# A change to a kernel

A Trainium2 kernel in Tile. Each change is traced through the code before it is run; then its result is given, and at the end why.

## The inputs

From the reference program:

~~~python
D_MODEL = 1024
BATCH = 1
SEQ = 512
DEPTH = 2
GRID_W = 64
CTX_LEN = 256
FOUR_GROUPS = 4
FOUR_GC = D_MODEL // 8
FOUR_WIDTH = FOUR_GROUPS * FOUR_GC
NA_HEADS = 8
NA_HEAD_DIM = D_MODEL // 16
NA_WIDTH = NA_HEADS * NA_HEAD_DIM
NA_WIN_ROWS = 8
NA_WIN_COLS = 16
POOL_SIZES = (2, 4, 8, 16)
POOL_GC = D_MODEL // len(POOL_SIZES)
MLP_HIDDEN = 4 * D_MODEL
N_MOD = 6
RMS_EPS = 1e-6
N_EVEN = (DEPTH + 1) // 2
N_ODD = DEPTH // 2
DEPTH_2 = 1
MEM_LEN = 256
HEAD_DIM = 64
NSA_HEADS = D_MODEL // 128
NSA_KV_HEADS = NSA_HEADS // 4
NSA_GROUP = NSA_HEADS // NSA_KV_HEADS
NSA_WIDTH = NSA_HEADS * HEAD_DIM
NSA_KV_WIDTH = NSA_KV_HEADS * HEAD_DIM
CMP_BLOCK = 32
CMP_STRIDE = 16
CMP_HIDDEN = 2 * HEAD_DIM
SLC_BLOCK = 64
N_SELECT = 8
WINDOW = 256
NSA_QBLOCK = SLC_BLOCK
GLA_HEADS = 4
GLA_DK = 64
GLA_DV = 128
GLA_KEY_WIDTH = GLA_HEADS * GLA_DK
GLA_VAL_WIDTH = GLA_HEADS * GLA_DV
GLA_GATE_RANK = 16
GLA_TAU = 16.0
GLA_CHUNK = 64
XATTN_HEADS = 4
XATTN_HEAD_DIM = 128
def setup_inputs(seed=0):
    out = dict(first_inputs(seed))
    for name, value in second_inputs(seed + 1).items():
        if name != "x":
            out[name + "_2"] = value
    return out
def setup_inputs(seed=0):
    import zlib
    import numpy as np
    out = dict(_drawn_inputs(seed))
    spreads = {}
    factors = {'norm1_g': 5.687,
     'q_norm_g': 8.0,
     'k_norm_g': 8.0,
     'rpb': 8.0,
     'ln_mix_g_2': 7.952,
     'nsa_gate_b_2': 8.0,
     'cmp_pos_k_2': 8.0,
     'cmp_w1_k_2': 6.755,
     'cmp_w2_k_2': 6.883,
     'cmp_pos_v_2': 7.015,
     'gla_b_alpha_2': 4.514,
     'gla_norm_g_2': 8.0,
     'ln_x_g_2': 8.0,
     'ln_mem_g_2': 8.0,
     'ln_ffn_g_2': 20.102,
     'conv_b_2': 26.399,
     'ln_final_g_2': 7.958}
    for name, (base, spread) in spreads.items():
        noise = np.random.default_rng([zlib.crc32(name.encode()), seed]).standard_normal(out[name].shape)
        drawn = base * np.exp(spread * noise) if base else spread * noise
        out[name] = __import__('jax').numpy.asarray(drawn.astype(out[name].dtype))
    for name, factor in factors.items():
        out[name] = (out[name] * factor).astype(out[name].dtype)
    return out
~~~

## The kernel

This version passes the check below. Parts that the changes do not touch are left out, as marked.

~~~python
import numpy as np
import concourse.bass as bass
import concourse.bacc as bacc
import concourse.tile as tile
from concourse import mybir
from concourse.bass_utils import run_bass_kernel_spmd
F32 = mybir.dt.float32
F32R = mybir.dt.float32r
I32 = mybir.dt.int32
AF = mybir.ActivationFunctionType
OP = mybir.AluOpType
AX = mybir.AxisListType
P = 128
T = 512
D = 1024
KT = D // P
EPS = 1e-6
MASKED = -1e30
PAGES = 54
# ... lines 20 to 25 stand in the diff
def _chunks(w, width):
    k, n = w.shape
    return np.ascontiguousarray(
        w.reshape(k // P, P, n // width, width).transpose(2, 1, 0, 3)).reshape(n // width, P, -1)
class _Vec:
    def __init__(self):
        self.at, self.n = {}, 0
    def add(self, name, n):
        self.at[name] = (self.n, n)
# ... lines 35 to 45 left out
    half = np.arange(P) // 64
    block = (half[:, None] == half[None, :]) / 64.0
    small = np.concatenate([ident, block], axis=1)
# ... lines 49 to 59 left out
    for j, first, n in ((1, 0, 3), (0, 0, 2), (3, 2, 2)):
# ... lines 61 to 80 left out
    reset = np.ones((P, T), f)
# ... lines 82 to 90 left out
def _layout(x, c, ctx, c_ctx, w_mod, b_mod, norm1_g, norm2_g, w_in_even, w_four, q_norm_g, k_norm_g,
# ... lines 92 to 117 left out
    at = np.cumsum([0, 512, 768, 24, 256, 256, 512, 512, 16, 2048])
    qa, kv, ga, qb, kb, vb, rb, al, mg = [w[:, at[i]:at[i + 1]] for i in range(9)]
    order = [0, 4, 1, 5, 2, 6, 3, 7]
    qa = qa.reshape(D, 8, 64)[:, order].reshape(D, 512)
    kc, vc, ks, vs, kw, vw = [kv[:, i * P:(i + 1) * P] for i in range(6)]
    merge = mg.reshape(D, 2, KT, P).transpose(0, 2, 1, 3).reshape(D, 2048)
    qk = [m[:, i * P:(i + 1) * P] for i in range(2) for m in (qb, kb)]
    a["w_in2"] = _chunks(cat([kc, vc, ks, kw, qa] + qk + [rb, merge], axis=1), 256)
    tm = [cat([vs, vw, ga, al, vb[:, :P]], axis=1), vb[:, P:]]
    for i, m in enumerate(tm):
        n = m.shape[1]
        a[f"w_tm{i}"] = m.reshape(2, 4, P, n).transpose(0, 2, 1, 3).reshape(2, P, 4 * n)
    a["gate_b"] = nsa_gate_b_2
    for s, w1, w2 in (("k", cmp_w1_k_2, cmp_w2_k_2), ("v", cmp_w1_v_2, cmp_w2_v_2)):
        a["cmp_w1" + s] = w1[0].reshape(2, 16, 64, P).transpose(0, 2, 1, 3).reshape(P, 2048)
        a["cmp_w2" + s] = w2[0]
    a["w_alpha2"] = gla_w_alpha2_2[0]
    bn = w_branch_nsa_2[0].reshape(8, 64, D)[order].reshape(512, D)
    a["w_branch"] = _chunks(cat([bn, w_branch_gla_2[0]], axis=0), 256)
    a["w_out2"] = _chunks(w_out_2[0], 256)
    a["w_xq"] = _chunks(w_xq_2[0], 256)
    a["w_xkv"] = _chunks(w_xkv_2[0], 256)
    a["w_xo"] = _chunks(w_xo_2[0], 512)
    up = w_up_2[0].reshape(D, 2, 22, P).transpose(0, 2, 1, 3).reshape(D, 5632)
# ... lines 142 to 161 left out
    put("q_scale", np.concatenate([np.tile(0.125 / slopes[:4], (64, 1)), np.tile(0.125 / slopes[4:], (64, 1))]))
    a["vec"] = vec
    return {n: np.ascontiguousarray(m) for n, m in a.items()}
class Fill:
    def __init__(self, *gens):
        self.gens = list(gens)
    def add(self, *gens):
        self.gens += gens
    def pump(self, cost):
        while cost > 0 and self.gens:
            c = next(self.gens[0], None)
            if c is None:
                self.gens.pop(0)
            else:
                cost -= c
class Kernel:
# ... lines 178 to 182 left out
        self.wpool = pool("weights")
        self.pages = pool("pages")
        self.small = pool("small")
        self.psum = pool("psum", space=bass.MemoryType.PSUM)
        self.dram = pool("dram", space=bass.MemoryType.DRAM)
        self.stop = stop
    def name(self, s):
        self.count += 1
# ... lines 191 to 198 stand in the diff
        return self.psum.tile([P, 512], F32, tag=s, bufs=BANKS[s], name=self.name("ps" + s))
    def tiny(self, n, s=None):
        tag, bufs = (s, 1) if s else ("ty", 40)
        return self.small.tile([P, n], F32, tag=tag, bufs=bufs, name=self.name(s or "ty"))
    def v(self, name, i=0, n=1):
        s = VEC.at[name][0] + i
        return self.vec[:, s:s + n]
    def load(self, src, n):
        raw = self.wpool.tile([P, 2048], F32, tag="raw", bufs=3, name=self.name("raw"))
# ... lines 208 to 213 left out
        hi = self.wpool.tile([P, 2048], F32R, tag="hi", bufs=2, name=self.name("whi"))
# ... lines 215 to 219 left out
    def weights(self, src, k, width):
        n = k * width
        hi, lo = self.split(self.load(src, n), n)
        return tuple(w[:, :n].rearrange("p (k c) -> p k c", k=k) for w in (hi, lo))
    def mm3(self, ps, a, b, first, last):
        mm = self.nc.tensor.matmul
        mm(ps, a[0], b[0], start=first, stop=False)
        mm(ps, a[0], b[1], start=False, stop=False)
        mm(ps, a[1], b[0], start=False, stop=last)
    def dense(self, w, acts, evac, width=256, n0=0, tokens=512, banks="mm", together=False):
        k = len(acts)
        tiles = range(width // P)
        ps = {}
        order = [(n, i) for i in range(k) for n in tiles] if together else [(n, i) for n in tiles for i in range(k)]
        for n, i in order:
            if i == 0:
                ps[n] = self.ps(banks)
            cut = lambda x: x[:, i, n * P:(n + 1) * P]
            self.mm3(ps[n][:, :tokens], (cut(w[0]), cut(w[1])), acts[i], i == 0, i == k - 1)
            if i == k - 1:
                evac(n0 + n, ps[n])
            yield 0.66 * tokens / 512
# ... lines 242 to 254 stand in the diff
        shape = src.shape
        hi = hi if hi is not None else self.page("hi", F32R)[:, :shape[-1]]
        lo = lo if lo is not None else self.page("lo", F32R)[:, :shape[-1]]
        nc.scalar.copy(hi, src)
        nc.vector.tensor_tensor(lo, src, hi.bitcast(F32), OP.subtract)
        return hi, lo
    def rsqrt(self, ps, n, scale):
        nc = self.nc
        x, y, t = self.tiny(n), self.tiny(n), self.tiny(n)
        nc.vector.tensor_scalar(x, ps, scale, EPS, OP.mult, OP.add)
        nc.vector.tensor_scalar(y.bitcast(I32), x.bitcast(I32), -0.5, 1597463007.0, OP.mult, OP.add)
        for s in (1.0, 0.25, 1.0 / 16):
            nc.vector.tensor_tensor(t, y, y, OP.mult)
            nc.vector.scalar_tensor_tensor(t, t, s, x, OP.mult, OP.mult)
            nc.vector.scalar_tensor_tensor(y, t, -3.0, y, OP.add, OP.mult)
        nc.vector.tensor_scalar(y, y, -0.125, None, OP.mult)
        return y
# ... lines 272 to 276 left out
        nc.scalar.activation(y, y, AF.Exp, scale=-0.5)
# ... lines 278 to 296 left out
    def rstd_tokens(self, sums, tokens, tables=False):
        ps = self.ps()
        n = tokens // P
# ... lines 300 to 307 stand in the diff
        return ps
    def norm(self, sums, keep=True, tables=False):
        r = self.rstd_tokens(sums, 512, tables)
        ps = self.spread(r, 512)
        if not keep:
            return r, ps
        row = self.page("row")
# ... lines 315 to 318 left out
        for _ in range(n // 2):
# ... lines 320 to 322 left out
    def modulated(self, h, row, gain, shift, dst=None):
# ... lines 324 to 326 left out
        hi, lo = dst or (self.page("uh", F32R), self.page("ul", F32R))
        nc.scalar.activation(hi, t, AF.Identity, bias=shift)
# ... lines 329 to 332 left out
        hi, lo = self.page("uh", F32R), self.page("ul", F32R)
        nc.scalar.activation(hi, h, AF.Copy, scale=gain)
        nc.vector.scalar_tensor_tensor(lo, h, gain, hi.bitcast(F32), OP.mult, OP.subtract)
        return hi, lo
    def wide_rsqrt(self, ms, n):
        nc = self.nc
        y, t = self.work("wy")[:, :n], self.work("wt")[:, :n]
        nc.scalar.activation(y, ms, AF.Ln, bias=self.eps)
        nc.scalar.activation(y, y, AF.Exp, scale=-0.5)
        nc.scalar.square(t, y)
        nc.vector.scalar_tensor_tensor(t, ms, EPS, t, OP.add, OP.mult)
        nc.vector.scalar_tensor_tensor(y, t, -3.0, y, OP.add, OP.mult)
        return y
# ... lines 346 to 350 left out
        sm = self.const.tile([P, 256], F32, name="ksmall")
        nc.sync.dma_start(sm, self.a["k_small"])
        self.ident, self.block = sm[:, :P], sm[:, P:]
        self.ones = self.const.tile([P, 1], F32, name="ones")
        nc.vector.memset(self.ones, 1.0)
        self.ones_e = self.const.tile([P, P], F32, name="ones_e")
# ... lines 357 to 366 left out
        both = self.v("c", 0, 16)
        nc.scalar.activation(e, both, AF.Exp, scale=-1.0)
# ... lines 369 to 402 left out
        for _ in range(n):
# ... lines 404 to 419 left out
        rows = []
# ... lines 421 to 426 left out
    def mod_direct(self, g):
        nc = self.nc
        rows = [self.ps(), self.ps()]
        for kq in range(4):
            raw = self.load(self.a["w_mod_b"][4 * g + kq], 2048).rearrange("p (k c) -> p k c", k=2)
            for k in range(2):
# ... lines 433 to 438 stand in the diff
        line = self.dram.tile([1024], F32, tag="line", bufs=4, name=self.name("line"))
        for h, ps in enumerate(rows):
            row = self.work("mrow")
            nc.scalar.copy(row[0:1, :], ps[0:1, :])
            nc.gpsimd.dma_start(line[h * 512:(h + 1) * 512].rearrange("(o c) -> o c", o=1), row[0:1, :])
        got = self.tiny(8)
# ... lines 445 to 481 left out
        row, crow = got["row"], got["crow"]
# ... lines 483 to 486 left out
        vals = [self.page("val") for _ in range(4)]
        cvals = [self.page("cval") for _ in range(2)]
        for cc in range(2):
# ... lines 490 to 509 left out
        def first(i):
            self.go(projs[i])
            pairs[i]["pv"] = self.ps("v")
        units = []
# ... lines 514 to 517 left out
        fill = Fill(projs[1], self.some(four, 16), projs[2], self.some(four, 16), projs[3], four)
# ... lines 519 to 525 left out
        def evac(n, ps):
            nc.vector.scalar_tensor_tensor(x[n], ps, self.mv(0, 2, n), x[n], OP.mult, OP.add)
            self.square_into(sums, x[n])
        for cc in range(4):
# ... lines 530 to 533 left out
        for _ in range(n):
# ... lines 535 to 542 left out
        for cc in range(2):
# ... lines 544 to 548 left out
            ps = self.ps("mm")
# ... lines 550 to 556 left out
                ps = self.ps("mm")
# ... lines 558 to 564 left out
            ps = self.ps("mm")
# ... lines 566 to 578 left out
            ms = self.ps("mm")
# ... lines 580 to 589 left out
        for hh in range(2):
# ... lines 591 to 595 left out
            ps = self.ps("mm")
# ... lines 597 to 605 left out
    def transposed(self, parts):
        nc = self.nc
        out = []
        for s in range(0, len(parts), 4):
            some = parts[s:s + 4]
            ps = self.ps("t")
            for e, src in enumerate(some):
                n = src.shape[-1]
                nc.tensor.transpose(ps[:n, e * P:(e + 1) * P], src, self.ident)
            sb = self.work("pt")
            m = sum(src.shape[-1] == P for src in some) * P
            if m:
                nc.scalar.copy(sb[:, :m], ps[:, :m])
            if m < len(some) * P:
                k = some[-1].shape[-1]
                nc.vector.tensor_copy(sb[:k, m:m + P], ps[:k, m:m + P])
            out += [sb[:src.shape[-1], e * P:(e + 1) * P] for e, src in enumerate(some)]
        return out
    def weigh(self, dsts, weights, vals):
        for e in range(max(len(v) for v in vals)):
            for dst, ws, vs in zip(dsts, weights, vals):
                if e < len(vs):
                    self.nc.tensor.matmul(dst, vs[e], ws[e], start=e == 0, stop=e == len(vs) - 1)
    def na_unit(self, i, j, hh, pair, vals, cvals, y, first):
        nc = self.nc
        h = 2 * i + hh
        rows = slice(64 * hh, 64 * hh + 64)
        k0, n = ((0, 2), (0, 3), (1, 3), (2, 2))[j]
        w = n * P
        st = {}
# ... lines 636 to 644 left out
        def soft():
            sw, sc = st["s"]
            pw, pc = self.work("pw"), self.work("pc")
            b = pair["b", hh]
            bias = (b[1][:, :256], b[0][:, :384], b[0][:, :384], b[1][:, 256:])[j]
            m = self.tiny(4)
            nc.vector.tensor_tensor_reduce(pw[:, :w], sw[:, :w], bias, 1.0, -3e38, OP.add, OP.max, m[:, 0:1])
            nc.vector.reduce_max(m[:, 1:2], sc, AX.X)
            nm, r = self.tiny(1), self.tiny(1)
# ... lines 654 to 659 stand in the diff
            nc.vector.tensor_scalar(pc[:, :256], pc[:, :256], r, None, OP.mult)
            st["p"] = [pw[:, e * P:(e + 1) * P] for e in range(n)] + [pc[:, :P], pc[:, P:256]]
        def turn():
            pair["t", j, hh] = self.transposed(st["p"])
        def out():
            pv = pair["pv"]
            vs = [vals[k0 + e] for e in range(n)] + cvals
            self.weigh([pv[64 * k:64 * k + 64, j * P:(j + 1) * P] for k in range(2)],
                       [pair["t", j, k] for k in range(2)],
# ... lines 669 to 679 stand in the diff
        for g in range(4):
            hid = [None] * 8
            def act(n, ps):
                r, q = self.work("relu"), self.work("rsq")
# ... lines 684 to 711 left out
    def layer1_mixer(self, h, sums):
        nc = self.nc
        ip = self.tiny(64, "ip")
# ... lines 715 to 736 stand in the diff
                else:
                    s = m // 2
                    eng.tensor_tensor(nxt[:, first + s:end - s], cur[:, first:end - 2 * s],
# ... lines 740 to 762 stand in the diff
                    cut = lambda t: t[:, 2 * g + k, n * P:(n + 1) * P]
                    self.mm3(ps, (cut(w[0]), cut(w[1])), pooled[2 * g + k], k == 0, k == 1)
# ... lines 765 to 767 left out
        self.dump("hm1", h)
        return sums
    def memory_inputs(self):
# ... lines 771 to 776 left out
        acts = self.halves(KT)
        for i, (hi, lo) in enumerate(acts):
            g = self.v("ln_mem", i)
            nc.scalar.activation(hi, mx[i], AF.Copy, scale=g)
            nc.vector.scalar_tensor_tensor(lo, mx[i], g, hi.bitcast(F32), OP.mult, OP.subtract)
        r = self.rstd_tokens(self.squares(mx), 256, tables=True)
        ps = self.spread(r, 256)
        row = self.page("mrow")
        nc.scalar.copy(row[:, :256], ps[:, :256])
# ... lines 786 to 805 stand in the diff
                             k == 0, k == KT - 1)
                nc.scalar.activation(self.mem_v[j][:, cc * 256:(cc + 1) * 256], ps[:, :256], AF.Copy,
                                     scale=rs[:, j:j + 1])
    def mixer2(self, x, sums):
        nc = self.nc
        xa = [self.gained(x[i], self.v("ln_mix", i)) for i in range(KT)]
# ... lines 812 to 818 stand in the diff
        self.fetch(kb[0], self.a["k_nsa"][:, :512])
        self.fetch(kb[1][:, :439], self.a["k_nsa"][:, 512:951])
        b_slc, b_win, b_cmp = kb[0], kb[1][:, :384], kb[1][:, 384:439]
        feats = {}
        def keep(name):
            def evac(n, ps):
                t = self.page(name)
                nc.vector.tensor_tensor(t, ps, row, OP.mult)
                feats[name, n] = t
            return evac
# ... lines 829 to 855 stand in the diff
        gates = self.tiny(96, "gates")
        for j in range(4):
            g = gates[:, 24 * j:24 * j + 24]
# ... lines 859 to 893 stand in the diff
                        cut = lambda t: t[:, 4 * b + k, n * P:(n + 1) * P]
                        self.mm3(ps, (cut(wb[0]), cut(wb[1])), acts[k], k == 0, k == 3)
                    nc.vector.scalar_tensor_tensor(ts[b], ts[b], 1.0, ps, OP.add, OP.mult)
                nc.vector.tensor_tensor(ts[0], ts[0], ts[1], OP.add)
                mix[o] = self.hilo(ts[0])
# ... lines 899 to 903 left out
        def evac(n, ps):
            nc.vector.scalar_tensor_tensor(x[n], ps, 0.5, x[n], OP.mult, OP.add)
            self.square_into(sums, x[n])
        for cc in range(4):
# ... lines 908 to 910 left out
    def gelu2(self, x, ps):
        nc = self.nc
        t = self.work("ge")[:ps.shape[0], :ps.shape[1]]
        nc.scalar.copy(x, ps)
        nc.scalar.square(t, ps)
        nc.vector.tensor_scalar(t, t, 0.044715, 1.0, OP.mult, OP.add)
# ... lines 917 to 933 stand in the diff
            ps = self.ps()
            for j in range(16):
# ... lines 936 to 941 stand in the diff
            nc.scalar.copy(g[:, :62], ps[:, :62])
            ps = self.ps()
            dst = self.small.tile([P, 128], F32, tag="cmp" + s, bufs=1, name=self.name("cmp"))
            for hd in range(2):
                gh = g[:, hd * 31:hd * 31 + 31]
                if s == "k":
                    nc.tensor.matmul(ps[hd * 64:hd * 64 + 64, :31], w2[:, :64], gh, start=True, stop=True)
                else:
                    nc.tensor.matmul(ps[:31, hd * 64:hd * 64 + 64], gh, w2[:, :64], start=True, stop=True)
            if s == "k":
                nc.scalar.activation(dst[:, :31], ps[:, :31], AF.Copy, scale=0.5)
# ... lines 953 to 960 stand in the diff
        rows = slice(64 * kv, 64 * kv + 64)
        ns = (j + 1) * P
        nw = min(3, j + 1) * P
# ... lines 964 to 971 stand in the diff
            nc.tensor.matmul(s2[:, :nw], qj, feats["k", 1][rows, k0 * P:k0 * P + nw], start=True, stop=True)
            nc.tensor.matmul(s2[:, 384:415], qj, kcmp[rows, :31], start=True, stop=True)
            st["s"] = s1, s2
        def soft():
            s1, s2 = st["s"]
            p1, p2 = self.work("p1"), self.work("p2")
            b_slc, b_win, b_cmp = biases
            m, e = self.tiny(3), self.tiny(3)
            parts = ((p1[:, :ns], s1[:, :ns], b_slc[:, 512 - ns:]),
                     (p2[:, :nw], s2[:, :nw], b_win[:, 384 - nw:]),
                     (p2[:, 384:415], s2[:, 384:415], b_cmp[:, 24 - 8 * j:55 - 8 * j]))
            for b, (p, s, bias) in enumerate(parts):
                nc.vector.tensor_tensor_reduce(p, s, bias, slope, -1e20, OP.add, OP.max, m[:, b:b + 1])
# ... lines 985 to 990 stand in the diff
            c = self.tiny(3)
            nc.vector.tensor_tensor(c[:, 0:2], e[:, 0:2], gj[:, 1:3], OP.mult)
            nc.vector.tensor_tensor(c[:, 2:3], e[:, 2:3], gj[:, 0:1], OP.mult)
            for b, (p, _, _) in enumerate(parts):
                nc.vector.tensor_scalar(p, p, c[:, b:b + 1], None, OP.mult)
# ... lines 996 to 1014 stand in the diff
        w2 = self.work("wa2")
        self.fetch(w2[:16, :256], self.a["w_alpha2"])
# ... lines 1017 to 1047 stand in the diff
                                OP.subtract)
# ... lines 1049 to 1068 stand in the diff
                nc.tensor.matmul(ps[:, cut], k[rows, cut], q[rows, cut], start=True, stop=True)
            t = self.page("att")
# ... lines 1071 to 1081 stand in the diff
            m, rows = c // 2, slice(64 * (c % 2), 64 * (c % 2) + 64)
# ... lines 1083 to 1106 stand in the diff
                for c in (2 * m, 2 * m + 1):
# ... lines 1108 to 1125 stand in the diff
        _, row = self.norm(sums)
        o = [None] * 4
        qs = [None] * 4
# ... lines 1129 to 1134 left out
        turns = {}
        units = [self.cross_unit(h, j, qs, o, turns, projs) for h in range(4) for j in range(4)]
# ... lines 1137 to 1139 left out
        def evac(n, ps):
            nc.vector.tensor_tensor(x[n], ps, x[n], OP.add)
            self.square_into(sums, x[n])
        for cc in range(2):
# ... lines 1144 to 1148 left out
        st = {}
# ... lines 1150 to 1177 left out
        xa = [self.gained(x[i], self.v("ln_ffn", i)) for i in range(KT)]
        _, row = self.norm(sums)
        sums, outs = [], []
        for g, (first, n) in enumerate(((0, 8), (8, 8), (16, 6))):
# ... lines 1182 to 1204 left out
            def evac(o, ps):
                nc.vector.tensor_tensor(x[o], ps, x[o], OP.add)
                if g == 2:
                    self.square_into(sums, x[o])
                    t = self.page("out")
                    nc.scalar.activation(t, x[o], AF.Copy, scale=self.v("ln_final", o))
                    outs.append(t)
# ... lines 1212 to 1217 left out
        _, row = self.norm(sums, keep=False)
# ... lines 1219 to 1221 left out
    def dump(self, name, tiles):
        if self.dbg:
            self.dbg(self, name, tiles)
# ... lines 1225 to 1250 left out
~~~

## The check

Each version is built for the chip and then run in the instruction-level simulator with its race detector on. The run must end, and the outputs must be finite and agree with the reference within bounds. A version can fail by a data race, a semaphore race, a deadlock, NaN or inf, wrong values, a read of memory that it has not written, or a refusal by the build. The simulator fills memory that was never written with NaN and refuses most reads of bytes that still belong to an earlier tile. Tile gives a tile its slot at its first write; tiles of one tag take their slots in the order in which the code first writes them, while other ready work may be reordered; a deadlock over slots is found when the kernel is built.

## Change 1, to the kernel above

~~~diff
--- before.py
+++ after.py
@@ -20,6 +20,8 @@
 WIDE = 528
 BANKS = {"mm": 2, "s": 3, "t": 2, "v": 1}
 WORK = 15
+EARLY = 4
+FILL2 = 3.5
 PERM = (np.arange(64)[:, None] + 64 * np.arange(8)[None, :]).reshape(-1)
 def _cols(v):
     return np.ascontiguousarray(v.reshape(-1, P).T)
@@ -191,8 +193,9 @@
         return f"{s}_{self.count}"
     def page(self, s, dtype=F32):
         return self.pages.tile([P, WIDE], dtype, tag="pg", bufs=PAGES, name=self.name(s))[:, :512]
-    def wide(self, s, dtype=F32):
-        return self.pages.tile([P, WIDE], dtype, tag="wk", bufs=WORK, name=self.name(s))
+    def wide(self, s, dtype=F32, page=False):
+        tag, bufs = ("pg", PAGES) if page else ("wk", WORK)
+        return self.pages.tile([P, WIDE], dtype, tag=tag, bufs=bufs, name=self.name(s))
     def work(self, s, dtype=F32):
         return self.wide(s, dtype)[:, :512]
     def ps(self, s="s"):
@@ -242,13 +245,14 @@
     def go(self, gen):
         for _ in gen:
             pass
-    def attend(self, units, fill, cost):
+    def attend(self, units, fill, cost, side=iter(())):
         deep = max(len(u) for u in units)
         for t in range(len(units) + deep - 1):
             for s in reversed(range(deep)):
                 u = t - s
                 if 0 <= u < len(units) and s < len(units[u]) and units[u][s]:
                     units[u][s]()
+            next(side, None)
             fill.pump(cost)
     def hilo(self, src, hi=None, lo=None):
         nc = self.nc
@@ -300,8 +304,8 @@
         for j in range(n):
             self.nc.tensor.matmul(ps[:, j:j + 1], sums[0][:, j * P:(j + 1) * P], self.ones, start=True, stop=True)
         return (self.rsqrt_act if tables else self.rsqrt)(ps[:, :n], n, 1.0 / D)
-    def spread(self, r, tokens):
-        ps = self.ps()
+    def spread(self, r, tokens, bank="s"):
+        ps = self.ps(bank)
         for j in range(tokens // P):
             self.nc.tensor.matmul(ps[:, j * P:(j + 1) * P], r[:, j:j + 1].to_broadcast([P, P]), self.ident,
                                   start=True, stop=True)
@@ -433,6 +437,7 @@
                 for h in range(2):
                     nc.tensor.matmul(rows[h][0:1, :], self.silu[:, 2 * kq + k, 0:1], raw[:, k, h * 512:(h + 1) * 512],
                                      start=kq == 0 and k == 0, stop=kq == 3 and k == 1)
+                    yield 0.86
         self.mod_columns(g, rows)
     def mod_columns(self, g, rows):
         nc = self.nc
@@ -654,6 +659,9 @@
             nc.vector.tensor_scalar(nm, m[:, 0:1], m[:, 1:2], -1.0, OP.max, OP.mult)
             nc.scalar.activation(pc[:, :256], sc, AF.Exp, bias=nm, accum_out=m[:, 3:4])
             nc.scalar.activation(pw[:, :w], pw[:, :w], AF.Exp, bias=nm, accum_out=m[:, 2:3])
+            st["e"] = m, r, pw, pc
+        def scale():
+            m, r, pw, pc = st["e"]
             nc.vector.tensor_tensor(r, m[:, 2:3], m[:, 3:4], OP.add)
             nc.vector.reciprocal(r, r)
             nc.vector.tensor_scalar(pw[:, :w], pw[:, :w], r, None, OP.mult)
@@ -669,11 +677,14 @@
                        [[v[:, (2 * i + k) * 64:(2 * i + k + 1) * 64] for v in vs] for k in range(2)])
             if j == 3:
                 y[4 + i] = self.hilo(pv)
-        return [scores, soft, None, turn, out if hh else None]
+        return [scores, soft, scale, turn, out if hh else None]
     def mlp(self, l, h, sums, to_natural=False):
         nc = self.nc
         _, row = self.norm(sums, keep=False, tables=True)
-        self.mod_direct((3, 9)[l])
+        if l == 0:
+            self.go(self.mod_direct(3))
+        else:
+            self.memory_values()
         sums = []
         u = [self.modulated(h[i], row, self.gain(1, l, i), self.mv(l, 3, i)) for i in range(KT)]
         out = h
@@ -715,22 +726,25 @@
         nc.sync.dma_start(ip, self.a["k_pool"])
         ps8 = self.tiny(8, "psg")
         nc.vector.tensor_tensor(ps8, self.v("pool_scale", 0, 8), self.modv[:, 48 + 16:48 + 24], OP.mult)
+        mem = Fill(self.memory_keys(), self.mod_direct(9))
+        mem.pump(0.1)
         _, row = self.norm(sums, keep=False, tables=True)
+        mem.pump(4)
         pooled = [None] * KT
-        for i in (6, 7, 4, 5, 2, 3, 0, 1):
+        edges = self.tiny(16 * KT, "edge")
+        def start(i):
             g = i // 2
             w = (2, 4, 8, 16)[g]
             t = self.work("mt")
             nc.vector.scalar_tensor_tensor(t, h[i], self.gain(0, 1, i), row, OP.mult, OP.mult)
-            up = self.wide("up")
+            up = self.wide("up", page=g >= 2)
             nc.vector.memset(up[:, 0:8], 0.0)
             nc.vector.memset(up[:, 520:528], 0.0)
             nc.scalar.activation(up[:, 8:520], t, AF.Identity, bias=self.mv(1, 0, i))
-            u = up[:, 8:520]
             cur, m = up, 1
-            eng = nc.gpsimd if g == 3 else nc.vector
+            eng = nc.gpsimd if g >= 2 else nc.vector
             while m < w:
-                nxt = self.wide("sm")
+                nxt = self.wide("sm", page=g >= 2)
                 if m == 1:
                     eng.tensor_tensor(nxt[:, 1:528], cur[:, 0:527], cur[:, 1:528], OP.add)
                     first, end = 1, 528
@@ -740,23 +754,34 @@
                                       cur[:, first + 2 * s:end], OP.add)
                     first, end = first + s, end - s
                 cur, m = nxt, 2 * m
-            s = cur[:, 8:520]
+            return i, w, up[:, 8:520], cur[:, 8:520]
+        def end(i, w, u, s):
+            g, k = i // 2, w // 2
             po = self.work("po")
-            nc.vector.scalar_tensor_tensor(po, s, 1.0 / w, u, OP.mult, OP.subtract)
-            k = w // 2
-            edge = self.tiny(16, "edge")
+            done = nc.vector.scalar_tensor_tensor(po, s, 1.0 / w, u, OP.mult, OP.subtract).ins
+            edge = edges[:, 16 * i:16 * i + 16]
             nc.vector.tensor_tensor(edge[:, :k], s[:, :k], ip[:, 16 * g:16 * g + k], OP.mult)
+            if k > 1:
+                nc.vector.tensor_tensor(edge[:, 8:8 + k], s[:, 512 - k:], ip[:, 16 * g + 8:16 * g + 8 + k], OP.mult)
             nc.vector.tensor_tensor(po[:, :k], edge[:, :k], u[:, :k], OP.subtract)
             if k > 1:
-                nc.vector.tensor_tensor(edge[:, 8:8 + k], s[:, 512 - k:], ip[:, 16 * g + 8:16 * g + 8 + k], OP.mult)
                 nc.vector.tensor_tensor(po[:, 512 - k:], edge[:, 8:8 + k], u[:, 512 - k:], OP.subtract)
             if i in (0, 3, 5, 7):
                 self.dump(f"pool{i}", [po])
             pooled[i] = self.hilo(po)
-        self.memory()
+            return done
+        far = [start(i) for i in (6, 7)]
+        near = [start(i) for i in (4, 5)]
+        for i in (2, 3, 0, 1):
+            done = end(*start(i))
+            mem.pump(4)
+        for st in near + far:
+            with self.tc.issue_after(done):
+                done = end(*st)
+        mem.pump(1e9)
         w = self.weights(self.a["w_pool"][0], 8, 256)
         sums = []
-        for g in (2, 1, 0, 3):
+        for g in (1, 0, 2, 3):
             for n in range(2):
                 ps = self.ps()
                 for k in range(2):
@@ -786,20 +811,23 @@
         rs = self.tiny(2, "memr")
         nc.vector.tensor_copy(rs, r)
         self.mem = acts, row, rs
-    def memory(self):
-        nc = self.nc
-        acts, row, rs = self.mem
+    def memory_keys(self):
+        nc = self.nc
+        acts, row, _ = self.mem
         self.mem_k = [self.page("memk"), self.page("memk")]
-        self.mem_v = [self.page("memv"), self.page("memv")]
         def key(n, ps):
             nc.vector.tensor_tensor(self.mem_k[n // 2][:, (n % 2) * 256:(n % 2) * 256 + 256], ps[:, :256],
                                     row[:, :256], OP.mult)
         for cc in range(2):
-            self.go(self.dense(self.weights(self.a["w_xkv"][cc], KT, 256), acts, key, n0=2 * cc, tokens=256))
+            yield from self.dense(self.weights(self.a["w_xkv"][cc], KT, 256), acts, key, n0=2 * cc, tokens=256)
+    def memory_values(self):
+        nc = self.nc
+        acts, _, rs = self.mem
+        self.mem_v = [self.page("memv"), self.page("memv")]
         for cc in range(2):
             w = self.weights(self.a["w_xkv"][2 + cc], KT, 256)
             for j in range(2):
-                ps = self.ps()
+                ps = self.ps("mm")
                 for k in range(KT):
                     cut = lambda t: t[:, j * P:(j + 1) * P]
                     self.mm3(ps[:, :256], (cut(acts[k][0]), cut(acts[k][1])), (w[0][:, k], w[1][:, k]),
@@ -812,7 +840,7 @@
         r, row = self.norm(sums, tables=True)
         kept = self.dram.tile([KT, P, T], F32, name="kept")
         for i in range(KT):
-            nc.gpsimd.dma_start(kept[i], x[i])
+            nc.scalar.dma_start(kept[i], x[i])
         rs = self.tiny(4, "rs4")
         nc.vector.tensor_copy(rs, r)
         kb = [self.page("kb"), self.page("kb")]
@@ -829,27 +857,34 @@
         def w_in2(i):
             return self.weights(self.a["w_in2"][i], KT, 256)
         self.go(self.dense(w_in2(0), xa, keep("c"), together=True))
-        kcmp, vcmp = self.compress(feats["c", 0], feats["c", 1])
-        self.dump("kcmp", [kcmp[:, :31]])
+        cmps = []
+        compress = self.compress(feats["c", 0], feats["c", 1], cmps)
+        next(compress)
         tm = [[self.page("tm") for _ in range(4)] for _ in range(2)]
-        for half, n in ((0, 424), (1, 384)):
+        def token_major(half, n, bank):
             ws = [self.weights(self.a[f"w_tm{half}"][s], 4, n) for s in range(2)]
             for j in range(4):
-                ps = self.ps()
+                ps = self.ps(bank)
                 for k in range(KT):
                     w = ws[k // 4]
                     cut = lambda t: t[:, j * P:(j + 1) * P]
                     self.mm3(ps[:, :n], (cut(xa[k][0]), cut(xa[k][1])), (w[0][:, k % 4], w[1][:, k % 4]),
                              k == 0, k == KT - 1)
+                    yield 0.5
                 nc.scalar.activation(tm[half][j][:, :n], ps[:, :n], AF.Copy, scale=rs[:, j:j + 1])
+        self.go(token_major(0, 424, "s"))
+        decays = self.gla_decays(tm)
+        next(compress)
         self.go(self.dense(w_in2(1), xa, keep("k")))
-        qs = []
+        next(compress)
+        kcmp, vcmp = cmps
+        self.dump("kcmp", [kcmp[:, :31]])
+        qs = {}
         def keep_q(n, ps):
-            t = self.page("q")
-            nc.vector.scalar_tensor_tensor(t, ps, self.v("q_scale", n), row, OP.mult, OP.mult)
-            qs.append(t)
-        for cc in range(2):
-            self.go(self.dense(w_in2(2 + cc), xa, keep_q, n0=2 * cc))
+            qs[n] = self.page("q")
+            nc.vector.scalar_tensor_tensor(qs[n], ps, self.v("q_scale", n), row, OP.mult, OP.mult)
+        self.go(self.dense(w_in2(2), xa, keep_q))
+        late_q = self.dense(w_in2(3), xa, keep_q, n0=2)
         gb = self.tiny(24, "gb")
         src = self.a["gate_b"]
         nc.sync.dma_start(gb, bass.AP(tensor=src.tensor, offset=src.offset, ap=[[0, P], [1, 24]]))
@@ -859,35 +894,50 @@
             nc.vector.tensor_tensor(g, tm[0][j][:, 256:280], gb, OP.add)
         nc.scalar.activation(gates, gates, AF.Tanh, scale=0.5)
         nc.vector.tensor_scalar(gates, gates, 0.5, 0.5, OP.mult, OP.add)
-        o_nsa = [self.page("on") for _ in range(4)]
-        o_gla = []
-        units = []
-        for j in range(4):
-            turn = {}
-            for i in range(4):
-                for kv in range(2):
-                    units.append(self.nsa_unit(j, i, kv, turn, qs, feats, kcmp, vcmp, tm[0], (b_slc, b_win, b_cmp),
-                                               gates, o_nsa))
-        fill = Fill(self.gla(o_gla, w_in2, xa, row, tm))
-        self.attend(units, fill, 2.0)
+        o_nsa, o_gla = [None] * 4, [None] * 4
+        turns = {}
+        def first(i):
+            if i == 2:
+                self.go(late_q)
+        units = [self.nsa_unit(j, i, kv, turns, qs, feats, kcmp, vcmp, tm[0], (b_slc, b_win, b_cmp), gates, o_nsa,
+                               first)
+                 for i in range(4) for j in range(4) for kv in range(2)]
+        shared = {}
+        def project(what, n):
+            def evac(m, ps):
+                t = self.page("g" + what)
+                nc.vector.tensor_tensor(t, ps, row, OP.mult)
+                if what == "r":
+                    th = self.work("th")
+                    nc.scalar.activation(th, t, AF.Tanh, scale=0.5)
+                    nc.vector.scalar_tensor_tensor(t, th, 1.0, t, OP.add, OP.mult)
+                shared.setdefault((what, n), []).append(t)
+            yield from self.dense(w_in2((4 if what == "qk" else 6) + n), xa, evac)
+        gated = {}
+        def gate(o):
+            def evac(_, ps):
+                t = self.page("gt")
+                nc.vector.tensor_tensor(t, ps, row, OP.mult)
+                nc.scalar.activation(t, t, AF.Tanh, scale=0.5)
+                gated.setdefault(o, []).append(t)
+            yield from self.dense(w_in2(8 + o), xa, evac)
+        fill = Fill(late_q, project("qk", 0), token_major(1, 384, "mm"), project("r", 0), project("qk", 1),
+                    project("r", 1), *[gate(o) for o in range(EARLY)])
+        side = self.gla(o_gla, tm, decays, shared)
+        self.attend(units, fill, FILL2, side)
         fill.pump(1e9)
+        for _ in side:
+            pass
         self.dump("o_nsa", o_nsa)
         self.dump("o_gla", o_gla)
-        o_nsa = [self.hilo(t) for t in o_nsa]
-        o_gla = [self.hilo(t) for t in o_gla]
         mix = [None] * KT
         for cc in range(4):
             wb = self.weights(self.a["w_branch"][cc], KT, 256)
             for n in range(2):
                 o = 2 * cc + n
-                ts = []
-                def gate(_, ps):
-                    t = self.work("gt")
-                    nc.vector.tensor_tensor(t, ps, row, OP.mult)
-                    nc.scalar.activation(t, t, AF.Tanh, scale=0.5)
-                    ts.append(t)
-                self.go(self.dense(w_in2(8 + o), xa, gate))
-                us = []
+                if o not in gated:
+                    self.go(gate(o))
+                ts = gated[o]
                 for b, acts in enumerate((o_nsa, o_gla)):
                     ps = self.ps()
                     for k in range(4):
@@ -917,17 +967,22 @@
         nc.vector.tensor_tensor(t, t, x, OP.mult)
         nc.scalar.activation(t, t, AF.Tanh, scale=0.7978845608028654)
         nc.vector.scalar_tensor_tensor(x, t, 1.0, x, OP.add, OP.mult)
-    def compress(self, kc, vc):
-        nc = self.nc
-        res = []
-        for s, src in (("k", kc), ("v", vc)):
-            z = self.wpool.tile([P, 2048], F32, tag="raw", bufs=3, name=self.name("z"))[:, :992]
+    def compress(self, kc, vc, res):
+        nc = self.nc
+        names = "kv"
+        zs, w1s, w2s, gs = [], [], [], []
+        both = self.wpool.tile([P, 2048], F32, tag="raw", bufs=3, name=self.name("z"))
+        for at, s, src in zip((0, 992), names, (kc, vc)):
+            z = both[:, at:at + 992]
             for hd in range(2):
                 rows = slice(hd * 64, hd * 64 + 64)
                 nc.gpsimd.dma_start(z[0:64, hd * 496:hd * 496 + 496], src[rows, :496])
                 nc.gpsimd.dma_start(z[64:128, hd * 496:hd * 496 + 496], src[rows, 16:512])
             z = z.rearrange("p (n j) -> p n j", j=16)
-            nc.vector.tensor_tensor(z, z, self.v("pos_" + s, 0, 16)[:, None, :].to_broadcast([P, 62, 16]), OP.add)
+            nc.gpsimd.tensor_tensor(z, z, self.v("pos_" + s, 0, 16)[:, None, :].to_broadcast([P, 62, 16]), OP.add)
+            zs.append(z)
+        yield
+        for s, z in zip(names, zs):
             w1 = self.load(self.a["cmp_w1" + s], 2048).rearrange("p (j m) -> p j m", j=16)
             w2 = self.work("cw2")
             self.fetch(w2[:, :64], self.a["cmp_w2" + s])
@@ -936,6 +991,10 @@
                 nc.tensor.matmul(ps[:62, :P], z[:, :, j], w1[:, j], start=j == 0, stop=j == 15)
             g = self.work("cg")
             self.gelu2(g[:62, :P], ps[:62, :P])
+            gs.append(g)
+            w2s.append(w2)
+        yield
+        for s, w2, g in zip(names, w2s, gs):
             ps = self.ps()
             nc.tensor.transpose(ps[:, :62], g[:62, :P], self.ident[:62, :62])
             g = self.work("cgt")
@@ -953,8 +1012,8 @@
             else:
                 nc.scalar.activation(dst[:31, :], ps[:31, :128], AF.Copy, scale=0.5)
             res.append(dst)
-        return res
-    def nsa_unit(self, j, i, kv, turns, qs, feats, kcmp, vcmp, tm, biases, gates, o_nsa):
+        yield
+    def nsa_unit(self, j, i, kv, turns, qs, feats, kcmp, vcmp, tm, biases, gates, o_nsa, first):
         nc = self.nc
         h = 4 * kv + i
         slope = 2.0 ** -(h + 1)
@@ -964,8 +1023,9 @@
         k0 = j + 1 - nw // P
         st = {}
         def scores():
-            if i == 0 and kv == 0:
-                turns["pv"] = self.ps("v")
+            if j == 0 and kv == 0:
+                first(i)
+                turns["pv", i] = self.ps("v")
             qj = qs[i][rows, j * P:(j + 1) * P]
             s1, s2 = self.ps("s"), self.ps("s")
             nc.tensor.matmul(s1[:, :ns], qj, feats["k", 0][rows, :ns], start=True, stop=True)
@@ -985,6 +1045,9 @@
             nc.vector.tensor_scalar(m, m, -1.0, None, OP.mult)
             for b, (p, _, _) in enumerate(parts):
                 nc.scalar.activation(p, p, AF.Exp, bias=m[:, b:b + 1], accum_out=e[:, b:b + 1])
+            st["e"] = parts, e, p1, p2
+        def scale():
+            parts, e, p1, p2 = st["e"]
             nc.vector.tensor_scalar(e, e, 1e-30, None, OP.max)
             nc.vector.reciprocal(e, e)
             gj = gates[:, 24 * j + 3 * h:24 * j + 3 * h + 3]
@@ -996,19 +1059,18 @@
             st["p"] = ([p1[:, k * P:(k + 1) * P] for k in range(j + 1)]
                        + [p2[:, k * P:(k + 1) * P] for k in range(nw // P)] + [p2[:, 384:415]])
         def turn():
-            turns[i, kv] = self.transposed(st["p"])
+            turns[j, kv] = self.transposed(st["p"])
         def out():
-            pv = turns["pv"]
+            pv = turns["pv", i]
             vals = [[tm[k][:, g * 64:g * 64 + 64] for k in range(j + 1)]
                     + [tm[k0 + k][:, P + g * 64:P + g * 64 + 64] for k in range(nw // P)]
                     + [vcmp[:31, g * 64:g * 64 + 64]] for g in range(2)]
-            self.weigh([pv[64 * g:64 * g + 64, i * P:(i + 1) * P] for g in range(2)],
-                       [turns[i, g] for g in range(2)], vals)
-            if i == 3:
-                for t in range(4):
-                    nc.scalar.copy(o_nsa[t][:, j * P:(j + 1) * P], pv[:, t * P:(t + 1) * P])
-        return [scores, soft, None, turn, out if kv else None]
-    def gla(self, out, w_in2, xa, row, tm):
+            self.weigh([pv[64 * g:64 * g + 64, j * P:(j + 1) * P] for g in range(2)],
+                       [turns[j, g] for g in range(2)], vals)
+            if j == 3:
+                o_nsa[i] = self.hilo(pv)
+        return [scores, soft, scale, turn, out if kv else None]
+    def gla_decays(self, tm):
         nc = self.nc
         reset = self.page("kg")
         self.fetch(reset, self.a["k_gla"][:, P:])
@@ -1017,31 +1079,32 @@
         ps = self.ps()
         for j in range(4):
             nc.tensor.transpose(ps[:16, j * P:(j + 1) * P], tm[0][j][:, 280:296], self.ident)
-        al = self.page("al")
+        al = self.work("al")
         nc.scalar.copy(al[:16, :], ps[:16, :])
+        out = []
         for n in range(2):
-            yield from self.gla_pair(out, n, w_in2, xa, row, tm, reset, w2, al)
-    def gla_pair(self, out, n, w_in2, xa, row, tm, reset, w2, al):
+            ps = self.ps()
+            nc.tensor.matmul(ps, w2[:16, n * P:(n + 1) * P], al[:16, :], start=True, stop=True)
+            z, e, b = self.work("gz"), self.work("ge"), self.page("gb")
+            nc.scalar.activation(z, ps, AF.Identity, bias=self.v("b_alpha", n))
+            nc.scalar.activation(e, z, AF.Abs)
+            nc.scalar.activation(e, e, AF.Exp, scale=-1.0)
+            nc.scalar.activation(e, e, AF.Ln, bias=self.ones)
+            nc.vector.scalar_tensor_tensor(z, z, 0.0, e, OP.min, OP.subtract)
+            nc.vector.tensor_tensor_scan(b, reset, z, 0.0, OP.mult, OP.add)
+            out.append(b)
+        return out
+    def gla(self, out, tm, decays, shared):
+        for n in range(2):
+            while len(shared.get(("qk", n), ())) < 2:
+                yield
+            yield from self.gla_pair(out, n, tm, decays[n], shared)
+    def gla_pair(self, out, n, tm, b, shared):
         nc = self.nc
         def val(m, h, rows=slice(0, P)):
             return tm[0][m][rows, 296:424] if h == 0 else tm[1][m][rows, (h - 1) * P:h * P]
-        qk = []
-        def keep(_, ps):
-            t = self.page("gqk")
-            nc.vector.tensor_tensor(t, ps, row, OP.mult)
-            qk.append(t)
-        yield from self.dense(w_in2(4 + n), xa, keep)
-        q, k = qk
-        ps = self.ps()
-        nc.tensor.matmul(ps, w2[:16, n * P:(n + 1) * P], al[:16, :], start=True, stop=True)
+        q, k = shared["qk", n]
         z, e = self.work("gz"), self.work("ge")
-        nc.scalar.activation(z, ps, AF.Identity, bias=self.v("b_alpha", n))
-        nc.scalar.activation(e, z, AF.Abs)
-        nc.scalar.activation(e, e, AF.Exp, scale=-1.0)
-        nc.scalar.activation(e, e, AF.Ln, bias=self.ones)
-        nc.vector.scalar_tensor_tensor(z, z, 0.0, e, OP.min, OP.subtract)
-        b = self.work("gb")
-        nc.vector.tensor_tensor_scan(b, reset, z, 0.0, OP.mult, OP.add)
         b3 = b.rearrange("p (c t) -> p c t", t=64)
         last = b3[:, :, 63:64]
         nc.vector.tensor_tensor(z.rearrange("p (c t) -> p c t", t=64), last.to_broadcast([P, 8, 64]), b3,
@@ -1049,20 +1112,22 @@
         decay = self.tiny(8, "dec")
         nc.scalar.activation(decay, b3[:, :, 63], AF.Exp, scale=1.0 / 16)
         nc.scalar.activation(z, z, AF.Exp, scale=1.0 / 16)
-        nc.vector.tensor_tensor(z, k, z, OP.mult)
         nc.scalar.activation(e, b, AF.Exp, scale=-1.0 / 16)
         nc.scalar.activation(b, b, AF.Exp, scale=1.0 / 16)
+        yield
+        nc.vector.tensor_tensor(z, k, z, OP.mult)
         nc.vector.tensor_tensor(k, k, e, OP.mult)
         nc.vector.scalar_tensor_tensor(q, q, 0.125, b, OP.mult, OP.mult)
-        ps = self.ps()
+        yield
+        ps = self.ps("mm")
         for m in range(4):
             nc.tensor.transpose(ps[:, m * P:(m + 1) * P], z[:, m * P:(m + 1) * P], self.ident)
         ktok = self.page("ktok")
         nc.scalar.copy(ktok, ps)
-        yield 1.3
+        yield
         att = []
         for hh in range(2):
-            ps = self.ps()
+            ps = self.ps("mm")
             rows = slice(64 * hh, 64 * hh + 64)
             for m in range(4):
                 cut = slice(m * P, (m + 1) * P)
@@ -1071,11 +1136,13 @@
             nc.vector.tensor_tensor(t.rearrange("p (b i) -> p b i", b=4), ps.rearrange("p (b i) -> p b i", b=4),
                                     self.glamask[:, None, :].to_broadcast([P, 4, P]), OP.mult)
             att.append(t)
-            yield 0.9
+            yield
+        while len(shared.get(("r", n), ())) < 2:
+            yield
         st = [self.page("st"), self.page("st")]
         def state(c):
             return st[c // 4][:, (c % 4) * P:(c % 4 + 1) * P]
-        incs = [self.ps(), self.ps()]
+        incs = [self.ps("mm"), self.ps("mm")]
         def inc(c):
             return incs[c % 2][:, (c // 2) * P:(c // 2 + 1) * P]
         for c in range(7):
@@ -1083,24 +1150,16 @@
             for hh in range(2):
                 nc.tensor.matmul(inc(c)[64 * hh:64 * hh + 64], ktok[rows, m * P + 64 * hh:m * P + 64 * hh + 64],
                                  val(m, 2 * n + hh, rows), start=True, stop=True)
-                yield 0.22
         for c in range(7):
             if c == 0:
                 nc.vector.tensor_copy(state(c), inc(c))
             else:
                 nc.vector.scalar_tensor_tensor(state(c), state(c - 1), decay[:, c:c + 1], inc(c), OP.mult, OP.add)
-        srs = []
-        def keep_r(_, ps):
-            t, th = self.page("r"), self.work("th")
-            nc.vector.tensor_tensor(t, ps, row, OP.mult)
-            nc.scalar.activation(th, t, AF.Tanh, scale=0.5)
-            nc.vector.scalar_tensor_tensor(t, th, 1.0, t, OP.add, OP.mult)
-            srs.append(t)
-        yield from self.dense(w_in2(6 + n), xa, keep_r)
+        yield
         for hh in range(2):
             h = 2 * n + hh
             rows = slice(64 * hh, 64 * hh + 64)
-            ps = self.ps()
+            ps = self.ps("mm")
             for m in range(4):
                 a = att[hh][:, m * P:(m + 1) * P]
                 nc.tensor.matmul(ps[:, m * P:(m + 1) * P], val(m, h), a, start=True, stop=False)
@@ -1108,18 +1167,21 @@
                     if c:
                         nc.tensor.matmul(ps[:, c * 64:(c + 1) * 64], state(c - 1)[rows],
                                          q[rows, c * 64:(c + 1) * 64], start=False, stop=c % 2 == 1)
-                yield 1.0
             o, sq = self.page("go"), self.work("gsq")
             nc.scalar.copy(o, ps)
-            nc.scalar.square(sq, o)
-            ms = self.ps()
-            nc.tensor.matmul(ms, self.ones_e, sq, start=True, stop=True)
-            rr = self.wide_rsqrt(ms, 512)
-            nc.vector.tensor_scalar(o, o, self.v("gla_g"), -0.25, OP.mult, OP.mult)
-            nc.vector.tensor_tensor(o, o, rr, OP.mult)
-            nc.vector.tensor_tensor(o, o, srs[hh], OP.mult)
-            out.append(o)
-            yield 0.9
+            nc.scalar.square(sq, ps)
+            yield
+            ps = self.ps("mm")
+            for j in range(4):
+                nc.tensor.matmul(ps[:, j:j + 1], sq[:, j * P:(j + 1) * P], self.ones, start=True, stop=True)
+            r = self.rsqrt(ps[:, :4], 4, 1.0 / P)
+            sr = shared["r", n][hh]
+            nc.vector.scalar_tensor_tensor(o, o, 0.5, sr, OP.mult, OP.mult)
+            yield
+            ps = self.spread(r, 512, "mm")
+            nc.vector.scalar_tensor_tensor(o, o, self.v("gla_g"), ps, OP.mult, OP.mult)
+            out[h] = self.hilo(o)
+            yield
     def cross(self, x, sums):
         nc = self.nc
         xa = [self.gained(x[i], self.v("ln_x", i)) for i in range(KT)]
~~~

### Trace

1. The diff, hunk by hunk.
 - Constants: `EARLY = 4`, `FILL2 = 3.5`. `BANKS` stays mm 2, s 3, t 2, v 1.
 - `wide` may draw from tag `pg`; `attend` takes a `side` generator, stepped once per round before `fill.pump`; `spread` takes a bank name.
 - `mod_direct` becomes a generator; it holds two `s` banks across yields.
 - `na_unit` gets a separate `scale` stage.
 - `mlp` runs `memory_values` in layer 1; `layer1_mixer` splits into start and end, with `mem` filling and `issue_after`.
 - `memory` splits into keys (pages `memk`, tag mm) and values (mm).
 - `mixer2`: `kept` DMAs from ACT, `compress` in three parts, `token_major` generator, `late_q`, `project`, `gate`, a new fill list, gla as `side`.
 - `compress`: one raw tile for both z, add on gpsimd.
 - `nsa_unit`: order i outer, j inner; `scale` stage; `hilo(pv)`.
 - gla: decays made early, the PSUM tiles of `gla_pair` move from tag `s` to `mm`, its results go through `hilo`.

2. Layer-1 PSUM. `mem.pump(0.1)` takes one yield of `memory_keys`, leaving one mm tile open; `norm` then uses only `s`. Do the two `s` rows of `mod_direct(9)` starve anything? `memory_keys` gives 32 yields of 0.33, so the rows open inside the later pumps. `start` and `end` take no PSUM, and `mem.pump(1e9)` finishes both generators before the mixer's own `self.ps()`. Closed.

3. Do edges and boundaries in `end` read written bytes? `edges` is [P, 128], and slice 16*i..16*i+15 ends at 127 for i=7. For w=16, k=8: `edge[:, :8]` and `edge[:, 8:16]` are written before their reads. The gpsimd adds for g >= 2 read and write SBUF only, so the rule of the Trainium skill's GPSIMD page that PSUM is out of reach is kept. Closed.

4. `compress`: z uses elements 0..991 and 992..1983 of a 2048 tile. It stays live over `token_major(0, ...)`, whose loads go round the other two of 3 raw slots. Its last reader, `z[:, :, j]`, comes at the second `next(compress)`, with the k and v weights in those two slots. `res` is filled at the third `next`, before `kcmp, vcmp = cmps`. Closed.

5. Names in `nsa_unit`: units 0..15 need `qs[0]`, `qs[1]`, made by `self.go(self.dense(w_in2(2), ...))`. Unit 16 is i=2, j=0, kv=0 and calls `first(2)`, which drains `late_q`. `turns["pv", i]` has one v bank, read by `hilo(pv)` at j=3 of the last kv. Unit 8 has scores at t=8, unit 7's out stage comes at t=11; the next pv tile is first written only in unit 9's `out` at t=13, after that. Closed.

6. Next the mm banks. `dense` defaults to `banks="mm"` and yields 0.66 after every k step, so fill can stop with an accumulation open. The side generator also takes mm tiles, once two together: `incs = [self.ps("mm"), self.ps("mm")]`. Question: is a fill accumulation open at that point, and if so can its bank come free?

7. Pump arithmetic with 3.5 per round; overshoot is not carried. A 0.66 generator gives 6 yields per round, `token_major` at 0.5 gives 7.
 - t=0: late_q 6. t=1: 12. t=2: 16, then qk0 2. t=3: qk0 8. t=4: 14.
 - t=5: qk0 16 (1.32 used), 2.18 left, token_major 5.
 - t=6: 12. t=7: 19. t=8: 26.
 - t=9: token_major 32 (3.0 used), 0.5 left, r0 1. t=10: 7. t=11: 13.
 - t=12: r0 16 (1.98 used), 1.52 left: 0.86, 0.20, -0.46, so qk1 3.

8. Side arithmetic, one step per round before the pump. Rounds 0..5 yield in `while len(shared.get(("qk", n), ())) < 2`. Round 6: the exponentials. Round 7: z, k, q products. Round 8: transposes to `ps("mm")` and `ktok`. Rounds 9 and 10: the two att tiles. Rounds 11 and 12: `while len(shared.get(("r", n), ())) < 2` still yields, since r0's second evac comes in pump 12. Round 13: the loop exits and `incs` is traced.

9. State at round 13: `project("qk", 1)` has done n=0 with i=0, 1, 2. Its tile, call it X, was first written and holds one of the two mm slots. Five k steps and `evac` are traced later, in pump 13. A single mm request by the side could use the other slot, so rounds 8 to 10 are harmless. Here `incs[0]` takes the other slot at c=0, and `incs[1]`, first written at c=1, needs X to be released.

10. Could the rest of X's chain simply be scheduled ahead of `incs[1]`? Its matmuls need only weights and xa, which are ready, so they can. X is released only after its evac, though: `t = self.page("g" + what)` and `nc.vector.tensor_tensor(t, ps, row, OP.mult)`. That write is the first write of a `pg` tile.

11. Which `pg` tiles come before it in code order? In round 13: `st = [self.page("st"), self.page("st")]`. `st[0]` is first written by `state(0)` from `inc(0)`, in `incs[0]`; that can proceed. `st[1]` is first written at c=4: `state(4)` reads `state(3)`, and that chain reads `inc(1)` and `inc(3)`, both in `incs[1]`. Tiles of one tag are first written in code order, so the evac page follows `st[1]` however many of the 54 pages are free.

12. The cycle: `incs[1]` waits for X's slot; X's release waits for evac; evac's page waits for the first write of `st[1]`; that waits for `state(3)`, hence for `incs[1]`. The old code had `incs` and the projection in one generator, with `incs` read out before `keep_r` started, so no chain was ever open there.

13. Does a small error in counting remove it? A safe stop exists only where a yield count is 0, 8 or 16 within `dense`, and the count is 3. The unseen lines hold none of the costs used: `Fill.pump`, `attend`, `dense` and `FILL2` are printed. The cycle depends on trace order only, not on timing.

14. Remaining places. `gate`'s `gt` pages feed `ts[b]` and are read once per o. `spread(r, 512, "mm")` and the rsqrt sums take one mm tile each, with an open fill tile in the other; neither needs a second. `sq` is written by `square(sq, ps)` on ACT with a PSUM input, legal. The SBUF total cannot be formed from the printed lines, and no growth of the pools' `bufs` is visible.

15. Weighing: one fault, certain from the trace order at round 13: two mm tiles requested while a fill accumulation holds one of two banks, with the `pg` order blocking its evacuation. The build's slot allocation should meet this before any simulation. The forecast is a deadlock found at build.

Verdict before the run: it deadlocks (chance of passing: 7 in 100).

### Result

The version deadlocked.

~~~text
DeadlockException: Deadlock detected!
Tile dec_1968_10408 (needed by I-10409, InstActivation from kernel.py::1113) is waiting for a slot of tag 'dec' of pool 'small' (bufs=1); all of that tag's slots are held by dec_1749_9321.
Tile whi_1923_10203 (needed by I-10205, InstTensorCopy from kernel.py::220) is waiting for a slot of tag 'hi' of pool 'weights' (bufs=2); all of that tag's slots are held by whi_1834_9769, whi_1885_10017.
Tile psmm_1851_9829 (needed by I-9832, InstMatmult from kernel.py::1151) is waiting for a slot of tag 'mm' of pool 'psum' (bufs=2); all of that tag's slots are held by psmm_1836_9775, psmm_1850_9828.
Tile raw_2050_10818 (needed by I-10819, InstDMACopy from kernel.py::211) is waiting for a slot of tag 'raw' of pool 'weights' (bufs=3); all of that tag's slots are held by raw_1922_10201, raw_1970_10425, raw_2014_10630.
Tile pss_1878_9985 (needed by I-9987, InstMatmult from kernel.py::1032) is waiting for a slot of tag 's' of pool 'psum' (bufs=3); all of that tag's slots are held by pss_1863_9902, pss_1864_9903, pss_1877_9984.
Tile pst_1888_10039 (needed by I-10040, InstMatmult from kernel.py::619) is waiting for a slot of tag 't' of pool 'psum' (bufs=2); all of that tag's slots are held by pst_1868_9951, pst_1870_9958.
If the tiles on a line above must be live at the same time, raise bufs= for their tag or give some of them another tag.
  line 1310, in kernel: nc = build(arrays)
  line 1304, in build: with tile.TileContext(nc) as tc:
~~~

## Trying a fix

Steps 9 to 12 found it: psmm_1851_9829 is incs[1], psmm_1850_9828 incs[0], psmm_1836_9775 the open fill tile. incs needs banks outside mm. Pair 1 meets gate(2) likewise, and pages then run out: 54 are live after st[1], before gate(2)'s second page, so EARLY must fall.

~~~diff
--- before.py
+++ after.py
@@ -21,5 +21,5 @@
 BANKS = {"mm": 2, "s": 3, "t": 2, "v": 1}
 WORK = 15
-EARLY = 4
+EARLY = 2
 FILL2 = 3.5
 PERM = (np.arange(64)[:, None] + 64 * np.arange(8)[None, :]).reshape(-1)
@@ -1143,5 +1143,5 @@
         def state(c):
             return st[c // 4][:, (c % 4) * P:(c % 4 + 1) * P]
-        incs = [self.ps("mm"), self.ps("mm")]
+        incs = [self.ps(), self.ps()]
         def inc(c):
             return incs[c % 2][:, (c // 2) * P:(c // 2 + 1) * P]
~~~

With tag s, incs[1] waits at worst for soft of the current unit, which needs no mm bank and no later page. Two separate banks still keep the row tiles apart. With EARLY = 2 the fill ends in round 23, before pair 1 takes incs, and later page waits can be met by hh = 1 matmuls. The risks are the page count, which is full near round 27, and the order of wk tiles. Chance of passing: 76 in 100.

The patched version passed the check.

The run confirms that the printed deadlock is gone; the patched version was not run on a chip. Moving `incs` to tag `s` cures the fault. It gives up their place in `mm`, so `incs[1]` may wait for `soft` of the current unit. `EARLY = 2` gives up two of the four gates projected during attention. Its page count is by hand and rests in part on left-out lines, and no run tested that hunk alone, so its need is not proven.

## Why change 1 failed

The rule that decides the case is the stated check's: tiles of one tag are first written in code order. The `pg` page that would let the fill's accumulation leave its bank therefore comes after `st[1]`, and free pages elsewhere do not help. No line of the message names this `pg` step, so it rests on the code alone.

Before the change `incs` drew from tag `s`, and the same generator read them out before it began the next projection. The other waits in the message look like followers.

On a chip. The build stops while the instructions are being ordered, so no program exists and nothing reaches a chip.

The trace in hindsight. The forecast was right. Steps 7 to 9 decided it, with the pump and side counts that put `incs` at round 13; steps 10 to 12 supply the `pg` order that closes the cycle.

Step 14 is false where it says the `gt` pages "are read once per o": in the mixing loop `ts[0]` is read by the `scalar_tensor_tensor`, by the add and by both instructions of `hilo`, four times, and `ts[1]` twice. It does not touch the finding. The result settles the doubt in step 13 about a miscount. Step 15 speaks of one fault; whether the page supply is a second one stays open, since the patched version changed both places at once.

To carry over. When a generator interleaved with another is moved to a PSUM tag that the other also uses, count where the other can stop mid-accumulation, and check whether any step needs more slots at once than the other then leaves free. Then follow the other chain's evacuation through the first-write order of its destination tag.
